# A change to a kernel

A Trainium2 kernel in raw Bass. Each change is traced through the code before it is run; then its result is given, and at the end why.

## The inputs

From the reference program:

~~~python
D_MODEL = 1024
BATCH = 1
SEQ = 1024
DEPTH = 1
DEC_BATCH = 1
DEC_SEQ = 1024
PAST_LEN = 128
N_HEADS_A = 8
HEAD_DIM_A = 64
DILATED_CONFIGS = ((128, 1), (512, 4), (2048, 16))
N_HEADS_B = 8
Q_LORA_RANK = 256
KV_LORA_RANK = 128
QK_NOPE_DIM = 64
QK_ROPE_DIM = 32
V_HEAD_DIM = 64
WIDTH_A = N_HEADS_A * HEAD_DIM_A
WIDTH_B = N_HEADS_B * V_HEAD_DIM
MIX_WIDTH = WIDTH_A + WIDTH_B
IN_PROJ_WIDTH = 3 * WIDTH_A + Q_LORA_RANK + KV_LORA_RANK + QK_ROPE_DIM
D_FF = 2816
CONV_WIDTH = 3
ROPE_THETA = 10000.0
EPS = 1e-6
Q_BLOCK = 128
NEG = -1e30
kernel_name = "hymba_dilated_mla_convffn_encoder"
_drawn_inputs = setup_inputs
def setup_inputs(seed: int = 0) -> dict:
    key = jax.random.key(seed)
    ks = jax.random.split(key, 20)
    f32 = jnp.float32
    def w(k, shape, fan_in):
        return jax.random.normal(k, shape, f32) * (fan_in ** -0.5)
    def gain(k, shape):
        return 1.0 + 0.1 * jax.random.normal(k, shape, f32)
    return {
        "x_prompt": jax.random.normal(ks[0], (BATCH, SEQ, D_MODEL), f32),
        "x_sample": jax.random.normal(ks[1], (DEC_BATCH, DEC_SEQ, D_MODEL), f32),
        "g_attn": gain(ks[2], (DEPTH, D_MODEL)),
        "w_in": w(ks[3], (DEPTH, D_MODEL, IN_PROJ_WIDTH), D_MODEL),
        "g_q_lora": gain(ks[4], (DEPTH, Q_LORA_RANK)),
        "w_uq": w(ks[5], (DEPTH, Q_LORA_RANK, N_HEADS_B * (QK_NOPE_DIM + QK_ROPE_DIM)), Q_LORA_RANK),
        "g_kv_lora": gain(ks[6], (DEPTH, KV_LORA_RANK)),
        "w_ukv": w(ks[7], (DEPTH, KV_LORA_RANK, N_HEADS_B * (QK_NOPE_DIM + V_HEAD_DIM)), KV_LORA_RANK),
        "g_out_a": gain(ks[8], (DEPTH, WIDTH_A)),
        "g_out_b": gain(ks[9], (DEPTH, WIDTH_B)),
        "w_o": w(ks[10], (DEPTH, MIX_WIDTH, D_MODEL), MIX_WIDTH),
        "g_ffn": gain(ks[11], (DEPTH, D_MODEL)),
        "w_up": w(ks[12], (DEPTH, D_MODEL, 2 * D_FF), D_MODEL),
        "w_conv": w(ks[13], (DEPTH, CONV_WIDTH, 2 * D_FF), CONV_WIDTH),
        "b_conv": 0.02 * jax.random.normal(ks[14], (DEPTH, 2 * D_FF), f32),
        "w_down": w(ks[15], (DEPTH, D_FF, D_MODEL), D_FF),
        "g_final": gain(ks[16], (D_MODEL,)),
    }
def setup_inputs(seed=0):
    import zlib
    import numpy as np
    out = dict(_drawn_inputs(seed))
    spreads = {}
    factors = {'b_conv': 5.052}
    for name, (base, spread) in spreads.items():
        noise = np.random.default_rng([zlib.crc32(name.encode()), seed]).standard_normal(out[name].shape)
        drawn = base * np.exp(spread * noise) if base else spread * noise
        out[name] = __import__('jax').numpy.asarray(drawn.astype(out[name].dtype))
    for name, factor in factors.items():
        out[name] = (out[name] * factor).astype(out[name].dtype)
    return out
~~~

## The kernel

This version passes the check below. Parts that the changes do not touch are left out, as marked.

~~~python
from contextlib import ExitStack
import concourse.bass as bass
from concourse import mybir
ALU = mybir.AluOpType
ACT = mybir.ActivationFunctionType
AXX = mybir.AxisListType.X
F32 = mybir.dt.float32
F32R = mybir.dt.float32r
BF16 = mybir.dt.bfloat16
P = 128
N_SEQ = 2
S = 1024
D = 1024
NT = S // P
NK = D // P
HEADS = 8
HA = 64
ROT = 32
HB = HA + ROT
WA = HEADS * HA
RQ, RKV = 256, 128
RC = RQ + RKV
F = 2816
NCH = F // (2 * P)
COL = 256
EPS = 1e-6
NEG_HUGE = -1e30
MASK_W = 2 * S - P
SCALE_A = float(HA) ** -0.5
SCALE_B = float(HB) ** -0.5
U_C, U_QK, U_V = 2, 4, 2
U_IN = U_C + U_QK + U_V
U_O = D // COL
U_ALL = U_IN + U_O
KV_COLS = RKV + ROT
EV_SEQ = (U_ALL - U_C) * NT
ROT_SEQ = (2 + U_QK) * NT
PHASES = 6
ENGINES = 4
LO_CREDIT = 2
EV_CREDIT = 4
YA_CREDIT = 2
ONE = 1
def encoder_kernel(nc: bass.Bass, x_seqs, g_attn, w_in, g_q, w_uq, g_kv, w_ukv, g_out, w_o, g_ffn,
                   w_up, conv_wb, w_down, g_final, ident, stack_ident, cos_a, sin_a, cos_b, sin_b,
                   log_count, out):
    with ExitStack() as ctx:
        used = set()
        def place(name, shape, dt, offset_kb):
            return nc.alloc_sbuf_tensor_at(name, shape, dt, offset=BASE + int(offset_kb * 1024))
        def sem(name):
            return ctx.enter_context(nc.semaphore(name))
        BASE = 16512
        R_O, R_C, R_Q, R_X, R_REST = 3.5, 35.5, 67.5, 131.5, 195.5
# ... lines 55 to 70 left out
        w_hi = [place(f"w_hi{i}", [P, NK, COL], F32R, R_O + 16 * i) for i in range(2)]
        w_lo = [place(f"w_lo{i}", [P, NK, COL], F32R, R_O + 16 * i + 8) for i in range(2)]
# ... lines 73 to 80 left out
        wst = place("wst", [P, NK, COL], F32, R_Q + 48)
# ... lines 82 to 115 left out
        NUQ, NUKV = HEADS * HB, HEADS * 2 * HA
# ... lines 117 to 124 left out
        x1 = place("x1", [P, NT, D], F32, R_C)
# ... lines 126 to 129 left out
        wost = place("wost", [P, NK, COL], F32, R_REST)
        gout = place("gout", [P, D], F32, R_REST + 8)
        xn = [place(f"xn{i}", [P, D], F32, R_X + 16 + 4 * i) for i in range(2)]
        gffn = place("gffn", [P, D], F32, R_X + 24)
# ... lines 134 to 145 left out
        pair = [ctx.enter_context(nc.psum_tensor(f"pair{i}", [P, 2 * 512], F32)) for i in range(4)]
        def bank(i):
            return pair[i // 2][:, 512 * (i % 2):512 * (i % 2) + 512]
        s_phase, s_passed = sem("phase_ended"), sem("wait_passed")
        s_idn, s_const, s_eps = sem("identity_landed"), sem("constants_landed"), sem("eps_set")
        s_x = [sem(f"x_tile_landed{i}") for i in range(2)]
        s_inw, s_gin, s_wst, s_whi, s_wlo = sem("input_tables_landed"), sem("input_gain_landed"), sem("w_unit_landed"), sem("w_hi_split"), sem("w_lo_split")
        s_ss, s_std, s_rs, s_xn = sem("squares_summed"), sem("rms_ready"), sem("rrms_ready"), sem("tile_normalised")
        s_tr, s_ahi, s_alo = sem("tile_transposed"), sem("act_hi_split"), sem("act_lo_split")
        s_mm, s_eva, s_evd = sem("unit_product_ready"), sem("unit_evicted_by_act"), sem("unit_evicted_by_dve")
        s_css, s_cstd, s_crs, s_cn = sem("c_squares"), sem("c_rms"), sem("c_rrms"), sem("c_normalised")
        s_ctr, s_chi, s_clo, s_rot = sem("c_transposed"), sem("c_hi_split"), sem("c_lo_split"), sem("rotary_products")
        s_bw, s_bhi, s_blo = sem("b_weights_landed"), sem("b_weights_hi"), sem("b_weights_lo")
        s_bmm, s_bea, s_bed = sem("b_product_ready"), sem("b_evicted_by_act"), sem("b_evicted_by_dve")
        s_logc = sem("log_count_landed")
        s_st = {n: sem(f"head_{n}_staged") for n in "qkv"}
        s_sc, s_max, s_nm, s_pr = sem("scores_ready"), sem("row_max"), sem("minus_max_ready"), sem("probs_ready")
        s_pt, s_pthi, s_ptlo = sem("probs_transposed"), sem("pt_hi_split"), sem("pt_lo_split")
        s_pv, s_ot, s_rden = sem("pv_ready"), sem("ot_evicted"), sem("rden_ready")
        s_mi, s_mihi, s_mid = sem("misc_bank_filled"), sem("misc_hi_split"), sem("misc_bank_free")
        s_vhi, s_vlo = sem("v_hi_split"), sem("v_lo_split")
        s_x1 = [sem(f"residual_landed{i}") for i in range(3)]
        s_og, s_gf2 = sem("output_gain_landed"), sem("mlp_gain_landed")
        s_ust = [sem(f"mlp_slot_landed{i}") for i in range(3)]
        s_cw = [sem(f"conv_taps_landed{b}") for b in range(4)]
        s_uhi, s_ulo = sem("mlp_w_hi_split"), sem("mlp_w_lo_split")
        s_up, s_ci, s_c0, s_cv = sem("up_ready"), sem("conv_middle"), sem("conv_left"), sem("conv_done")
        s_sg, s_h, s_hhi, s_hlo = sem("gate_silu"), sem("hidden_ready"), sem("hidden_hi"), sem("hidden_lo")
        s_dn, s_ya = sem("down_ready"), sem("down_added")
        s_uph, s_cih, s_th = sem("last_up_half_ready"), sem("conv_half_middle"), sem("conv_half_step")
        s_hp, s_hhip, s_hlop = sem("hidden_part_ready"), sem("hidden_part_hi"), sem("hidden_part_lo")
        s_warm = sem("table_loaded")
        s_gf, s_out = sem("final_gain_landed"), sem("output_written")
        block = ctx.enter_context(nc.Block())
        def await_(eng, semaphore, value):
            eng.wait_ge(semaphore, value)
            eng.sem_inc(s_passed, 1)
        def end(eng):
            eng.drain().then_inc(s_phase, 1)
        BODY = [(0, 3, "round", 3), (0, 4, "osum", 0), (0, 5, "round", 0), (0, 6, "osum", 1),
                (0, 7, "round", 1), (1, 0, "osum", 2), (1, 1, "round", 2), (1, 2, "osum", 3)]
        FIRST = 7
        PART = 3 * P
        H = S // 2
        HEAD0 = (0, 2, 3, 1)
        def steps(n, left):
            m = n * 8 + (FIRST if left else FIRST - 3)
            for off, t, use, a in BODY:
                here = left >= (1 if a == 3 else 2) if use == "round" else True
                if here or left or not off:
                    yield off, t, use if here else None, a, m
                if here:
                    m = m + 1
        @block.sync
        def _(sp):
            def begin(s, ph):
                await_(sp, s_phase, s * (PHASES * ENGINES) + (ph * ENGINES + ONE))
            w_in_v = w_in.rearrange("(k p) n -> p k n", p=P)
            w_o_v = w_o.rearrange("(k p) n -> p k n", p=P)
# ... lines 205 to 208 left out
            def stage(h, src, dst, width, n):
                if n == "v":
                    sp.dma_start(dst[n][:], src[:, :, bass.ds(h * width, width)]).then_inc(s_st[n], 16)
                    return
                for i in range(2):
                    if width == HA:
                        to, t = dst[n][:, :, i * HA:(i + 1) * HA], slice(0, NT)
                    else:
                        t = slice(i * NT // 2, (i + 1) * NT // 2)
                        to = dst[n][:, t, :]
                    sp.dma_start(to, src[:, t, bass.ds(h * width, width)]).then_inc(s_st[n], 16)
            def load_first(row):
                sp.dma_start(xt[0][:], x_v[row]).then_inc(s_x[0], 16)
                sp.dma_start(gin[:], g_attn.partition_broadcast(P)).then_inc(s_gin, 16)
            def load_input_weights(row):
                sp.dma_start(wst[:], w_in_v[:, :, 3 * WA:3 * WA + RQ]).then_inc(s_wst, 16)
                sp.dma_start(xt[1][:], x_v[row + 1]).then_inc(s_x[1], 16)
                sp.dma_start(cosa[:], cos_a).then_inc(s_inw, 16)
                sp.dma_start(sina[:], sin_a).then_inc(s_inw, 16)
# ... lines 228 to 233 left out
            with sp.Fori(0, N_SEQ) as s:
                await_(sp, s_out, s * (16 * NT) + ONE)
                sp.dma_start(glora[:, 0:RQ], g_q.partition_broadcast(P)).then_inc(s_inw, 16)
                sp.dma_start(glora[:, RQ:RC], g_kv.partition_broadcast(P)).then_inc(s_inw, 16)
                for t in range(2, NT):
                    await_(sp, s_tr, s * (3 * NT) + t - 1)
                    sp.dma_start(xt[t % 2][:], x_v[s * NT + t]).then_inc(s_x[t % 2], 16)
                    if t in (2, 4, 6):
                        u = t // 2
                        await_(sp, s_wlo, s * U_ALL + u)
                        if u == 1:
                            sp.dma_start(wst[:, :, 0:KV_COLS], w_in_v[:, :, 3 * WA + RQ:3 * WA + RC + ROT]).then_inc(s_wst, 16)
                        else:
                            sp.dma_start(wst[:], w_in_v[:, :, (u - 2) * COL:(u - 1) * COL]).then_inc(s_wst, 16)
                with sp.Fori(2, U_QK + U_V) as j:
                    await_(sp, s_wlo, s * U_ALL + j + U_C)
                    sp.dma_start(wst[:], w_in_v[:, :, bass.ds(j * COL, COL)]).then_inc(s_wst, 16)
                for i, n in enumerate("qkv"):
                    await_(sp, s_evd, s * EV_SEQ + (2 * (i + 1) if i < 2 else 2 * i + 1) * NT + EV_CREDIT)
                    if n == "v":
                        sp.dma_start(logc[:], log_count).then_inc(s_logc, 16)
                    stage(0, va if n == "v" else qk[:, :, i * WA:(i + 1) * WA], st_a, HA, n)
                end(sp)
                def attention(mixer, src_q, src_k, src_v, dst, width):
                    n0 = s * (2 * HEADS) + mixer * HEADS
                    srcs = dict(q=(src_q, width), k=(src_k, width), v=(src_v, HA))
                    if mixer == 0:
                        await_(sp, s_mi, n0 * 8 + 4)
                    for n in "qk":
                        stage(1, srcs[n][0], dst, srcs[n][1], n)
                    if mixer == 0:
                        await_(sp, s_vlo, n0 + 1)
                    stage(1, srcs["v"][0], dst, srcs["v"][1], "v")
                    with sp.Fori(0, HEADS - 2) as h:
                        n = n0 + h
                        await_(sp, s_mi, n * 8 + (FIRST - 1))
                        stage(h + 2, srcs["q"][0], dst, srcs["q"][1], "q")
                        await_(sp, s_vlo, n + 2)
                        stage(h + 2, srcs["v"][0], dst, srcs["v"][1], "v")
                        await_(sp, s_mi, n * 8 + (FIRST + 1))
                        stage(h + 2, srcs["k"][0], dst, srcs["k"][1], "k")
                def heads_landed(mixer):
                    for n, k in (("q", 32), ("k", 32), ("v", 16)):
                        await_(sp, s_st[n], (s * (2 * HEADS) + (mixer + 1) * HEADS) * k)
                begin(s, 1)
                attention(0, qk, qk[:, :, WA:2 * WA], va, st_a, HA)
                heads_landed(0)
                sp.dma_start(uq_st[:], w_uq.rearrange("(k p) n -> p k n", p=P)).then_inc(s_bw, 16)
                sp.dma_start(ukv_st[:], w_ukv).then_inc(s_bw, 16)
                end(sp)
                begin(s, 2)
                end(sp)
                begin(s, 3)
                for n, k in (("q", 32), ("k", 32), ("v", 16)):
                    sp.sem_inc(s_st[n], k)
                for i in range(3):
                    sp.dma_start(x1[:, i, :], x_v[s * NT + i]).then_inc(s_x1[i], 16)
                sp.dma_start(gout[:], g_out.partition_broadcast(P)).then_inc(s_og, 16)
                attention(1, qb, kb, vb, st_b, HB)
                heads_landed(1)
                await_(sp, s_mi, (s * (2 * HEADS) + (2 * HEADS - 1)) * 8 + (FIRST - 3))
                await_(sp, s_vlo, s * (2 * HEADS) + 2 * HEADS)
                sp.dma_start(wost[:], w_o_v[:, :, 0:COL]).then_inc(s_wst, 16)
                end(sp)
                begin(s, 4)
                sp.dma_start(gffn[:], g_ffn.partition_broadcast(P)).then_inc(s_gf2, 16)
                for i in range(3, NT):
                    sp.dma_start(x1[:, i, :], x_v[s * NT + i]).then_inc(s_x1[i % 3], 16)
                with sp.Fori(1, U_O) as j:
                    await_(sp, s_wlo, s * U_ALL + j + U_IN)
                    sp.dma_start(wost[:], w_o_v[:, :, bass.ds(j * COL, COL)]).then_inc(s_wst, 16)
                def slot_free(u):
                    await_(sp, s_ulo, s * (6 * NCH) + u - 2)
                def load_up(b, c, slot):
                    col = (b % 2) * F + (b // 2) * P
                    sp.dma_start(ust[slot][:].rearrange("p (k n) -> p k n", k=NK),
                                 w_up_v[:, :, bass.ds(c * (2 * P) + col, P)]).then_inc(s_ust[slot], 16)
                def load_taps(b, c):
                    sp.dma_start(cw[b][:], conv_wb[:, bass.ds(c * 16 + 4 * b, 4)]).then_inc(s_cw[b], 16)
                def load_down(f, c, slot):
                    sp.dma_start(ust[slot][:], w_down[bass.ds(c * (2 * P) + f * P, P), :]).then_inc(s_ust[slot], 16)
                await_(sp, s_xn, s * (4 * NT) + 2 * NT)
                for b in range(3):
                    load_up(b, 0, b % 3)
                    load_taps(b, 0)
                end(sp)
                begin(s, 5)
                slot_free(3)
                load_up(3, 0, 0)
                load_taps(3, 0)
                sp.dma_start(gfin[:], g_final.partition_broadcast(P)).then_inc(s_gf, 16)
                with sp.Fori(0, NCH - 1) as c:
                    for k, what in enumerate(("u0", "d0", "d1", "u1", "u2", "u3")):
                        slot_free(c * 6 + 4 + k)
                        if what[0] == "u":
                            b = int(what[1])
                            load_up(b, c + 1, (4 + k) % 3)
                            await_(sp, s_cv, (s * NCH + c) * 4 + b + 1)
                            load_taps(b, c + 1)
                        else:
                            load_down(int(what[1]), c, (4 + k) % 3)
                load_first(s * (-NT) + NT)
                for f in range(2):
                    slot_free(6 * NCH - 2 + f)
                    load_down(f, NCH - 1, (6 * NCH - 2 + f) % 3)
                await_(sp, s_up, (s * NCH + NCH) * 4)
                load_input_weights(s * (-NT) + NT)
                for t in range(NT):
                    await_(sp, s_xn, s * (4 * NT) + 3 * NT + t + 1)
                    sp.dma_start(out_v[s * NT + t], x1[:, t, :]).then_inc(s_out, 16)
                end(sp)
            sp.wait_ge(s_out, N_SEQ * 16 * NT + ONE)
            for t in range(2):
                sp.wait_ge(s_x[t], 16 * (N_SEQ * NT // 2 + 1))
            sp.wait_ge(s_gin, 16 * (N_SEQ + 1))
            sp.wait_ge(s_wst, 16 * (N_SEQ * U_ALL + 1))
            sp.wait_ge(s_inw, 16 * (N_SEQ * 4 + 2))
        @block.tensor
        def _(pe):
            def product(dst, passes):
                n = len(passes)
                for i, (lhs, rhs) in enumerate(passes):
                    mm = pe.matmul(dst, lhs, rhs, start=(i == 0), stop=(i == n - 1))
                return mm
            def transpose_tile(src, dst):
                for k in range(NK):
                    tr = pe.transpose(dst[:, k * P:(k + 1) * P], src[:, k * P:(k + 1) * P], idn[:])
                tr.then_inc(s_tr, 1)
            def unit(t, whi, wlo, n, dst, at_hi, at_lo):
                tok = slice(t * P, (t + 1) * P)
                passes = []
                for k in range(NK):
                    passes += [(at_hi[:, k, tok], whi[:, k, 0:n]), (at_hi[:, k, tok], wlo[:, k, 0:n]),
                               (at_lo[:, k, tok], whi[:, k, 0:n])]
                product(dst[:, 0:n], passes).then_inc(s_mm, 1)
            pe.wait_ge(s_idn, 16)
            with pe.Fori(0, N_SEQ) as s:
                def c_transposed(tc):
                    pe.wait_ge(s_cn, s * NT + tc + 1)
                    if tc >= 1:
                        pe.wait_ge(s_clo, s * NT + tc)
                    for k in range(3):
                        tr = pe.transpose(bank(6)[:, k * P:(k + 1) * P], cr[tc % 2][:, k * P:(k + 1) * P], idn[:])
                    tr.then_inc(s_ctr, 1)
# ... lines 378 to 401 left out
                def first_rounds(src_q, src_k, rows, ready=None):
                    for i, r in enumerate(HEAD0):
                        if ready and i in (0, 2):
                            pe.wait_ge(ready[0], ready[1 + i // 2])
                        src = src_q if r < 2 else src_k
                        if i == 2:
                            pe.wait_ge(s_clo, s * NT + NT)
                        for k in range(4):
                            tr = pe.transpose(bank(4 + i)[0:rows, k * P:(k + 1) * P], src[:, 4 * (r % 2) + k, 0:rows], idn[:])
                        tr.then_inc(s_mi, 1)
# ... lines 412 to 419 left out
                    def scores(e, t):
                        q = slice(t * P, (t + 1) * P)
                        for half in range(2):
                            k = slice(half * 512, half * 512 + 512)
                            mm = product(pair[t % 2][:, k], score_passes(e, q, k))
                        mm.then_inc(s_sc, 1)
                    def round_(r, m, heads_staged):
                        pe.wait_ge(s_mid, m + ONE)
                        if r % 2 == 0:
                            pe.wait_ge(s_st["q" if r < 2 else "k"], heads_staged * 32)
                        (prep_q if r < 2 else prep_k)(r % 2)
# ... lines 431 to 444 left out
                    def osum(n, g, m):
                        pe.wait_ge(s_ot, n * 4 + (g + 1 + ONE))
                        pe.wait_ge(s_mid, m + ONE)
                        for i in range(2):
                            mm = pe.matmul(bank(7)[:, i * HA:(i + 1) * HA], ot[:, i * P:(i + 1) * P], stk[:],
                                           start=True, stop=True)
                        mm.then_inc(s_mi, 1)
# ... lines 452 to 498 left out
                def prep(dst_rows, src):
                    def go(half):
                        for i in range(4):
                            tr = pe.transpose(bank(7)[0:dst_rows, i * P:(i + 1) * P], src[:, 4 * half + i, :], idn[:])
                        tr.then_inc(s_mi, 1)
                    return go
# ... lines 505 to 536 left out
                def up_half(b, half):
                    tok = slice(half * H, half * H + H)
                    passes = []
                    for k in range(NK):
                        passes += [(wu_hi[b][:, k, :], at2_hi[:, k, tok]), (wu_hi[b][:, k, :], at2_lo[:, k, tok]),
                                   (wu_lo[b][:, k, :], at2_hi[:, k, tok])]
                    return product(pair[b % 2][:, tok], passes)
                def up(b, c, first, last=False):
                    K = (s * NCH + c) * 4 + b
# ... lines 546 to 556 left out
                def mlp_input(t):
                    pe.wait_ge(s_xn, s * (4 * NT) + 2 * NT + t + 1)
                    if t >= 2:
                        pe.wait_ge(s_alo, s * (3 * NT) + 2 * NT + t - 1)
                    transpose_tile(xn[t % 2], pair[2 + t % 2])
                def wo_input(t):
                    pe.wait_ge(s_xn, s * (4 * NT) + NT + t + 1)
                    if t == 1:
                        pe.wait_ge(s_mid, s * (16 * HEADS) + (16 * HEADS + ONE))
                    if t >= 2:
                        pe.wait_ge(s_alo, s * (3 * NT) + NT + t - 1)
                    transpose_tile(xn[t % 2], pair[2 + t % 2])
# ... lines 569 to 610 left out
                def next_chunk(c, last):
                    up(0, c, False)
                    down(c - 1, False)
                    for b in range(1, 4):
                        up(b, c, False, last)
# ... lines 616 to 621 left out
        def _(act):
            def squares(src, n_cols, junk_buf, col, done, j0=0):
                act.activation(junk_buf[:, j0:j0 + n_cols], src, ACT.Square, accum_out=ss[:, col:col + 1]).then_inc(done, 1)
            def rms(col, n, n_cols, done, inc=True):
                op = act.activation(sd[:, col:col + n], ss[:, col:col + n], ACT.Sqrt, bias=eps[:, 0:1], scale=1.0 / n_cols)
                if inc:
                    op.then_inc(done, 1)
            def act_hi(t, src, idx, at_hi):
                act.wait_ge(s_tr, idx + 1)
                act.copy(at_hi[:, :, t * P:(t + 1) * P], src[:].rearrange("p (k n) -> p k n", k=NK)).then_inc(s_ahi, 1)
            def load_table(func):
                act.activation(warm[:], eps[:], func).then_inc(s_warm, 1)
            act.wait_ge(s_eps, 1)
            def tile_stats(t, s):
                act.wait_ge(s_x[t % 2], s * (16 * NT // 2) + 16 * (t // 2 + 1))
                squares(xt[t % 2][:], D, junk, 2 * t, s_ss)
                act.wait_ge(s_ss, s * (4 * NT) + t + 1)
                rms(2 * t, 1, D, s_std)
            def unit_hi(i, src, dst):
                act.wait_ge(s_wst, (i + 1) * 16)
                act.copy(dst, src).then_inc(s_whi, 1)
            load_table(ACT.Sqrt)
            tile_stats(0, 0)
            unit_hi(0, wst[:], wc_hi[0][:])
            tile_stats(1, 0)
            with act.Fori(0, N_SEQ) as s:
                xb = s * (4 * NT)
                tb = s * (3 * NT)
                def w_split(u, src, dst):
                    unit_hi(s * U_ALL + u, src, dst)
                def stats(t):
                    tile_stats(t, s)
                def c_hi(tc):
                    act.wait_ge(s_ctr, s * NT + tc + 1)
                    act.copy(ct_hi[:, :, tc * P:(tc + 1) * P],
                             bank(6)[:, 0:3 * P].rearrange("p (k n) -> p k n", k=3)).then_inc(s_chi, 1)
# ... lines 658 to 660 left out
                for t in range(NT):
                    if t + 1 < NT:
                        act_hi(t + 1, pair[2], tb + t + 1, at_hi)
                    if t + 2 < NT:
                        stats(t + 2)
                    c = cr[t % 2]
                    if t >= 2:
                        act.wait_ge(s_ctr, s * NT + t - 1)
                    act.wait_ge(s_mm, s * (U_ALL * NT) + 2 * t + 1)
                    act.copy(c[:, 0:RQ], bank(2 * t % 4)[:, 0:RQ]).then_inc(s_eva, 1)
                    act.wait_ge(s_mm, s * (U_ALL * NT) + 2 * t + 2)
                    act.copy(c[:, RQ:RC + ROT], bank((2 * t + 1) % 4)[:, 0:KV_COLS]).then_inc(s_eva, 1)
                    act.wait_ge(s_eva, s * (U_C * NT) + 2 * t + 2)
                    squares(c[:, 0:RQ], RQ, junk, 16 + 2 * t, s_css)
                    squares(c[:, RQ:RC], RKV, junk, 17 + 2 * t, s_css, RQ)
                    act.wait_ge(s_css, s * (2 * NT) + 2 * t + 2)
                    rms(16 + 2 * t, 1, RQ, s_cstd)
                    rms(17 + 2 * t, 1, RKV, s_cstd)
                    if t in (3, 5):
                        w_split(t // 2 + 1, wst[:], w_hi[t // 2 - 1][:])
                    if t >= 1:
                        c_hi(t - 1)
                with act.Fori(0, U_QK // 2) as j:
                    for e in range(2):
                        act.wait_ge(s_mm, s * (U_ALL * NT) + j * (2 * NT) + (U_C + e + 1) * NT)
                        w_split(j * 2 + 4 + e, wst[:], w_hi[e][:])
                c_hi(NT - 1)
                end(act)
                def attention(mixer, hi_q, hi_k, v2, ot, prob, st, scale, pt_hi, v_first, between, near_end):
                    n0 = s * (2 * HEADS) + mixer * HEADS
                    def prob_tile(e, n, t):
                        act.wait_ge(s_nm, n * 8 + t + 1)
                        act.activation(prob[t % 2][:], pair[t % 2][:], ACT.Exp, bias=nm[:, t % 4:t % 4 + 1],
                                       scale=scale, accum_out=den[:, e, t:t + 1]).then_inc(s_pr, 1)
                    def round_(r, m, e):
                        act.wait_ge(s_mi, m + 1)
                        (hi_q if r < 2 else hi_k)(e, r % 2)
                    def v_split(e, heads_staged):
                        act.wait_ge(s_st["v"], heads_staged * 16)
                        act.copy(v2[e][:, :, 0:HA], st["v"][:]).then_inc(s_vhi, 1)
                    def first_round(i, r):
                        act.wait_ge(s_mi, n0 * 8 + i + 1)
                        (hi_q if r < 2 else hi_k)(0, r % 2, bank(4 + i))
                    def evict(n, g):
                        act.wait_ge(s_pv, n * 4 + g + 1)
                        act.copy(ot[:], bank(6)[:, 0:2 * P]).then_inc(s_ot, 1)
                    def next_probs(e, n, t, left):
                        if t + 1 < NT:
                            prob_tile(e, n, t + 1)
                        elif left:
                            prob_tile(1 - e, n + 1, 0)
                    def step(n, t):
                        for hb in range(2):
                            act.wait_ge(s_pt, n * 16 + 2 * t + hb + 1)
                            act.copy(pt_hi[t // 2 % 2][:, 4 * hb:4 * hb + 4, t % 2 * P:(t % 2 + 1) * P],
                                     bank(4 + hb).rearrange("p (k n) -> p k n", k=4)).then_inc(s_pthi, 1)
# ... lines 717 to 732 left out
                    for i, r in enumerate(HEAD0):
                        first_round(i, r)
                    act.copy(v2[0][:, :, 0:HA], v_first).then_inc(s_vhi, 1)
                    prob_tile(0, n0, 0)
                    for t in range(3):
# ... lines 738 to 746 left out
                def hi_of(dst, rows):
                    def go(e, half, src=bank(7)):
                        act.copy(dst[e][0:rows, half * 512:half * 512 + 512], src[0:rows, :]).then_inc(s_mihi, 1)
                    return go
                load_table(ACT.Exp)
                act.wait_ge(s_st["v"], s * (2 * HEADS * 16) + 16)
                def b_weights_hi():
                    act.wait_ge(s_bw, (s * 2 + 2) * 16)
                    act.copy(uq_hi[:], uq_st[:]).then_inc(s_bhi, 1)
                    act.copy(ukv_hi[:], ukv_st[:]).then_inc(s_bhi, 1)
# ... lines 757 to 767 left out
                def o_stats(t):
                    act.activation(junk2[:, 0:WA], o[:, t, 0:WA], ACT.Square, accum_out=ss[:, 2 * t:2 * t + 1])
                    act.activation(junk2[:, WA:D], o[:, t, WA:D], ACT.Square, accum_out=ss[:, 2 * t + 1:2 * t + 2]).then_inc(s_ss, 1)
                    act.wait_ge(s_ss, xb + NT + t + 1)
                    rms(2 * t, 2, WA, s_std)
                load_table(ACT.Exp)
                def first_o_stats():
                    act.wait_ge(s_mid, (s * (2 * HEADS) + (2 * HEADS - 1)) * 8 + (FIRST - 3 + 1 + ONE))
                    o_stats(0)
# ... lines 777 to 789 left out
                def split(u3, slot, dst):
                    act.wait_ge(s_ust[slot], (s * (2 * NCH) + u3) * 16)
                    act.copy(dst, ust[slot][:]).then_inc(s_uhi, 1)
                def split_up(b, c_next, u3, slot):
                    split(u3, slot, wu_hi[b][:].rearrange("p k n -> p (k n)"))
                for b in range(2):
                    split_up(b, 0, 1, b)
                def x1_stats(t, base):
                    squares(x1[:, t, :], D, junk2 if base == 2 * NT else junk3, 2 * t, s_ss)
                    act.wait_ge(s_ss, xb + base + t + 1)
                    rms(2 * t, 1, D, s_std)
# ... lines 801 to 808 left out
                def conv(b, c):
                    K = (s * NCH + c) * 4 + b
                    act.wait_ge(s_up, K + 1)
                    act.wait_ge(s_cw[b], (s * NCH + c + 1) * 16)
                    dst = cg if b % 2 == 0 else cv
                    if b == 3:
                        act.wait_ge(s_hlo, (s * NCH + c) * 2 + (1 + ONE))
                    if b == 1:
                        act.wait_ge(s_hlo, (s * NCH + c) * 2 + ONE)
                    act.activation(dst[:], pair[b % 2][:], ACT.Identity, bias=cw[b][:, 3:4], scale=cw[b][:, 1:2]).then_inc(s_ci, 1)
                def conv_half(c, half):
                    K = (s * NCH + c) * 4 + 3
                    tok = slice(half * H, half * H + H)
                    if half == 0:
                        act.wait_ge(s_uph, s + 1)
                        act.wait_ge(s_cw[3], (s * NCH + c + 1) * 16)
                        act.wait_ge(s_hlo, (s * NCH + c) * 2 + (1 + ONE))
                    else:
                        act.wait_ge(s_up, K + 1)
                    act.activation(cv[:, tok], pair[1][:, tok], ACT.Identity, bias=cw[3][:, 3:4],
                                   scale=cw[3][:, 1:2]).then_inc(s_cih if half == 0 else s_ci, 1)
                def silu(f, c):
                    act.wait_ge(s_cv, (s * NCH + c) * 4 + 2 * f + 1)
                    act.activation(cg[:], cg[:], ACT.Silu).then_inc(s_sg, 1)
                def hidden_hi(f, c):
                    act.wait_ge(s_h, (s * NCH + c) * 2 + f + 1)
                    act.copy(h_hi[f][:], cv[:]).then_inc(s_hhi, 1)
                def chunk(c, first, last):
                    def next_up(b, k):
                        if not last:
                            split_up(b, c + 1, c * 2 + (4 + k) // 3 + 1, (4 + k) % 3)
# ... lines 840 to 879 left out
        def _(dve):
            def normalise(dst, src, gain, col, idx, halves=1):
                dve.wait_ge(s_std, idx + 1)
                dve.reciprocal(rs[:, col:col + halves], sd[:, col:col + halves]).then_inc(s_rs, 1)
                dve.wait_ge(s_rs, idx + 1)
                w = D // halves
                for i in range(halves):
                    c = slice(i * w, (i + 1) * w)
                    op = dve.scalar_tensor_tensor(dst[:, c], src[:, c], rs[:, col + i:col + i + 1], gain[:, c], ALU.mult, ALU.mult)
                op.then_inc(s_xn, 1)
            def act_lo(t, src, idx, at_hi, at_lo):
                dve.wait_ge(s_ahi, idx + 1)
                tok = slice(t * P, (t + 1) * P)
                dve.tensor_tensor(at_lo[:, :, tok], src[:].rearrange("p (k n) -> p k n", k=NK),
                                  at_hi[:, :, tok].bitcast(F32), ALU.subtract).then_inc(s_alo, 1)
            def rotate(dst, src, cos, sin, heads, width, ta, tb_, idx, done):
                h = width // 2
                bc = lambda a, n: a.unsqueeze(1).to_broadcast([P, heads, n])
                dve.tensor_tensor(ta, src, bc(cos, width), ALU.mult)
                dve.tensor_tensor(tb_[:, :, 0:h], src[:, :, h:width], bc(sin[:, 0:h], h), ALU.mult)
                dve.tensor_tensor(tb_[:, :, h:width], src[:, :, 0:h], bc(sin[:, h:width], h), ALU.mult).then_inc(s_rot, 1)
                dve.wait_ge(s_rot, idx + 1)
                dve.tensor_tensor(dst, ta, tb_, ALU.add).then_inc(done, 1)
# ... lines 903 to 907 left out
            def unit_lo(i, src, hi, lo):
                dve.wait_ge(s_whi, i + 1)
                dve.tensor_tensor(lo, src, hi.bitcast(F32), ALU.subtract).then_inc(s_wlo, 1)
            def first_tile(t, s):
                if t == 0:
                    dve.wait_ge(s_gin, (s + 1) * 16)
                normalise(xt[t][:], xt[t][:], gin[:], 2 * t, s * (4 * NT) + t)
# ... lines 915 to 918 left out
            with dve.Fori(0, N_SEQ) as s:
                xb = s * (4 * NT)
                tb = s * (3 * NT)
                def w_split(u, src, hi, lo):
                    unit_lo(s * U_ALL + u, src, hi, lo)
                def xnorm(t):
                    normalise(xt[t % 2][:], xt[t % 2][:], gin[:], 2 * t, xb + t)
                def c_lo(tc):
                    dve.wait_ge(s_chi, s * NT + tc + 1)
                    tok = slice(tc * P, (tc + 1) * P)
                    dve.tensor_tensor(ct_lo[:, :, tok], bank(6)[:, 0:3 * P].rearrange("p (k n) -> p k n", k=3),
                                      ct_hi[:, :, tok].bitcast(F32), ALU.subtract).then_inc(s_clo, 1)
                act_lo(0, pair[2], tb, at_hi, at_lo)
                w_split(1, wst[:, :, 0:KV_COLS], wc_hi[1][:], wc_lo[1][:])
                dve.wait_ge(s_inw, (s + 1) * 64)
                for t in range(NT):
                    if t + 1 < NT:
                        act_lo(t + 1, pair[2], tb + t + 1, at_hi, at_lo)
                    if t + 2 < NT:
                        xnorm(t + 2)
                    c = cr[t % 2]
                    q0 = 16 + 2 * t
                    dve.wait_ge(s_cstd, s * (2 * NT) + 2 * t + 2)
                    dve.reciprocal(rs[:, q0:q0 + 2], sd[:, q0:q0 + 2]).then_inc(s_crs, 1)
                    dve.wait_ge(s_crs, s * NT + t + 1)
                    dve.scalar_tensor_tensor(c[:, 0:RQ], c[:, 0:RQ], rs[:, q0:q0 + 1], glora[:, 0:RQ], ALU.mult, ALU.mult)
                    dve.scalar_tensor_tensor(c[:, RQ:RC], c[:, RQ:RC], rs[:, q0 + 1:q0 + 2], glora[:, RQ:RC], ALU.mult, ALU.mult)
                    rotate(krot[:, t, :].unsqueeze(1), c[:, RC:RC + ROT].unsqueeze(1), cosb[:, t, :], sinb[:, t, :], 1, ROT,
                           pra[t % 2][:, 0:ROT].unsqueeze(1), prb[t % 2][:, 0:ROT].unsqueeze(1), s * ROT_SEQ + t, s_cn)
                    if t in (3, 5):
                        w_split(t // 2 + 1, wst[:], w_hi[t // 2 - 1][:], w_lo[t // 2 - 1][:])
                    if t >= 1:
                        c_lo(t - 1)
                heads4 = lambda a: a.rearrange("p (h x) -> p h x", x=HA)
                with dve.Fori(0, U_QK // 2) as j:
                    for e in range(2):
                        for t in range(NT):
                            dve.wait_ge(s_mm, s * (U_ALL * NT) + j * (2 * NT) + (U_C + e) * NT + t + 1)
                            rotate(heads4(qk[:, t, bass.ds(j * (2 * COL) + e * COL, COL)]), heads4(bank(t % 4)[:, 0:COL]),
                                   cosa[:, t, :], sina[:, t, :], COL // HA, HA, heads4(pra[t % 2][:]), heads4(prb[t % 2][:]),
                                   s * ROT_SEQ + j * (2 * NT) + (e + 1) * NT + t, s_evd)
                        w_split(j * 2 + 4 + e, wst[:], w_hi[e][:], w_lo[e][:])
                for u in range(U_V):
                    for t in range(NT):
                        dve.wait_ge(s_mm, s * (U_ALL * NT) + (U_C + U_QK + u) * NT + t + 1)
                        dve.tensor_copy(va[:, t, u * COL:(u + 1) * COL], bank(t % 4)[:, 0:COL]).then_inc(s_evd, 1)
                c_lo(NT - 1)
                end(dve)
                def attention(mixer, lo_q, lo_k, v2, st, scale, pt_hi, pt_lo, v_first, between, near_end):
                    n0 = s * (2 * HEADS) + mixer * HEADS
                    def row_max(t, idx):
                        m, n = mx[:, t % 4:t % 4 + 1], nm[:, t % 4:t % 4 + 1]
                        sc = pair[t % 2][:]
                        if mixer == 0:
                            await_(dve, s_sc, idx + 1)
                            u0 = (NT - 1 - t) * P
                            dve.tensor_tensor_reduce(sc, sc, logc[:, u0:u0 + S], 1.0, -3e38, ALU.add, ALU.max, m).then_inc(s_max, 1)
                        else:
                            dve.wait_ge(s_sc, idx + 1)
                            dve.tensor_reduce(m, sc, AXX, ALU.max).then_inc(s_max, 1)
                        dve.wait_ge(s_max, idx + 1)
                        dve.tensor_scalar(n, m, -scale, None, ALU.mult).then_inc(s_nm, 1)
                    def round_(r, e, idx):
                        dve.wait_ge(s_mihi, idx + 1)
                        (lo_q if r < 2 else lo_k)(e, r % 2)
                    def v_split(e, idx):
                        dve.wait_ge(s_vhi, idx + 1)
                        dve.tensor_tensor(v2[e][:, :, HA:P], st["v"][:], v2[e][:, :, 0:HA].bitcast(F32), ALU.subtract).then_inc(s_vlo, 1)
                    def sums(e, g):
                        dve.reciprocal(rden[:, g % 2 * 2:g % 2 * 2 + 2], den[:, e, 2 * g:2 * g + 2]).then_inc(s_rden, 1)
                    def osum(e, n, g, col, m):
                        r2 = slice(g % 2 * 2, g % 2 * 2 + 2)
                        dve.wait_ge(s_mi, m + 1)
                        dve.wait_ge(s_rden, n * 4 + g + 1)
                        dve.tensor_tensor(o[:, 2 * g:2 * g + 2, bass.ds(col, HA)],
                                          bank(7)[:, 0:2 * HA].rearrange("p (i x) -> p i x", i=2),
                                          rden[:, r2].unsqueeze(2).to_broadcast([P, 2, HA]), ALU.mult).then_inc(s_mid, 1)
                    def step(n, t):
                        for hb in range(2):
                            dve.wait_ge(s_pthi, n * 16 + 2 * t + hb + 1)
                            dst = (slice(None), slice(4 * hb, 4 * hb + 4), slice(t % 2 * P, (t % 2 + 1) * P))
                            dve.tensor_tensor(pt_lo[t // 2 % 2][dst], bank(4 + hb).rearrange("p (k n) -> p k n", k=4),
                                              pt_hi[t // 2 % 2][dst].bitcast(F32), ALU.subtract).then_inc(s_ptlo, 1)
                    def body(e, n, col, left):
                        for off, t, use, a, m in steps(n, left):
# ... lines 1004 to 1019 left out
                    def first_round(i, r):
                        dve.wait_ge(s_mihi, n0 * 4 + i + 1)
                        (lo_q if r < 2 else lo_k)(0, r % 2, bank(4 + i))
# ... lines 1023 to 1027 left out
                    dve.wait_ge(s_vhi, n0 + 1)
                    dve.tensor_tensor(v2[0][:, :, HA:P], v_first, v2[0][:, :, 0:HA].bitcast(F32), ALU.subtract).then_inc(s_vlo, 1)
                    row_max(2, n0 * 8 + 2)
                    for t in range(3):
# ... lines 1032 to 1040 left out
                def lo_of(dst, hi, r0, r1):
                    def go(e, half, src=bank(7)):
                        c = slice(half * 512, half * 512 + 512)
                        dve.tensor_tensor(dst[e][r0:r1, c], src[r0:r1, :], hi[e][r0:r1, c].bitcast(F32),
                                          ALU.subtract).then_inc(s_mid, 1)
                    return go
                dve.wait_ge(s_logc, (s + 1) * 16)
                def b_weights_lo():
                    dve.wait_ge(s_bhi, s * 2 + 1)
                    dve.tensor_tensor(uq_lo[:], uq_st[:], uq_hi[:].bitcast(F32), ALU.subtract).then_inc(s_blo, 1)
                    dve.wait_ge(s_bhi, s * 2 + 2)
                    dve.tensor_tensor(ukv_lo[:], ukv_st[:], ukv_hi[:].bitcast(F32), ALU.subtract).then_inc(s_blo, 1)
                attention(0, lo_of(q2, q2, HA, P), lo_of(kll, khh, 0, P), v2_a, st_a, SCALE_A, pt_hi_a, pt_lo_a,
                          st_a["v"][:], b_weights_lo, lambda: None)
# ... lines 1055 to 1060 left out
                           s * ROT_SEQ + (1 + U_QK) * NT + t, s_bed)
                    dve.tensor_copy(by_head(kb[:, t, :], HB)[:, :, HA:HB], krot[:, t, :].unsqueeze(1).to_broadcast([P, HEADS, ROT]))
                    dve.wait_ge(s_bea, s * (2 * NT) + 2 * t + 2)
                    dve.tensor_copy(by_head(vb[:, t, :], HA), by_head(pair[2 + t % 2][:], 2 * HA)[:, :, HA:2 * HA]).then_inc(s_bed, 1)
                end(dve)
                def onorm(t):
                    if t >= 2:
                        dve.wait_ge(s_tr, tb + NT + t - 1)
                    normalise(xn[t % 2], o[:, t, :], gout, 2 * t, xb + NT + t, halves=2)
                def first_onorm():
                    dve.wait_ge(s_og, (s + 1) * 16)
                    onorm(0)
                attention(1, lo_of(ql, qh, 0, HB), lo_of(kl, kh, 0, HB), v2_b, st_b, SCALE_B, pt_hi_b, pt_lo_b,
                          vb[:, :, 0:HA], lambda: w_split(U_IN, wost[:], wo_hi[0][:], wo_lo[0][:]), first_onorm)
                onorm(1)
                end(dve)
                def add_unit(u, t):
                    if u == 0:
                        dve.wait_ge(s_x1[t % 3], (s * len(range(t % 3, NT, 3)) + t // 3 + 1) * 16)
                    dve.wait_ge(s_mm, s * (U_ALL * NT) + (U_IN + u) * NT + t + 1)
                    col = slice(u * COL, (u + 1) * COL)
                    dve.tensor_tensor(x1[:, t, col], bank(t % 4)[:, 0:COL], x1[:, t, col], ALU.add).then_inc(s_evd, 1)
                def split(u, slot, hi, lo):
                    dve.wait_ge(s_uhi, s * (6 * NCH) + u + 1)
                    dve.tensor_tensor(lo, ust[slot][:], hi.bitcast(F32), ALU.subtract).then_inc(s_ulo, 1)
                def split_up(b, u, slot):
                    split(u, slot, wu_hi[b][:].rearrange("p k n -> p (k n)"), wu_lo[b][:].rearrange("p k n -> p (k n)"))
                for t in range(NT):
                    act_lo(t, pair[2 + t % 2], tb + NT + t, at2_hi, at2_lo)
                    if t + 2 < NT:
                        onorm(t + 2)
                    if t >= 1:
                        add_unit(0, t - 1)
                    if t == 3:
                        w_split(U_IN + 1, wost[:], wo_hi[1][:], wo_lo[1][:])
                add_unit(0, NT - 1)
                w_split(U_IN + 2, wost[:], wo_hi[0][:], wo_lo[0][:])
                def xnorm2(t):
                    dve.wait_ge(s_tr, tb + (2 * NT + t - 1 if t >= 2 else 2 * NT))
                    normalise(xn[t % 2], x1[:, t, :], gffn, 2 * t, xb + 2 * NT + t)
# ... lines 1101 to 1105 left out
                for t in range(NT):
                    add_unit(2, t)
                dve.wait_ge(s_gf2, (s + 1) * 16)
                for t in range(NT):
                    add_unit(3, t)
# ... lines 1111 to 1119 left out
                def conv(b, c):
                    K = (s * NCH + c) * 4 + b
                    buf, u = (cg if b % 2 == 0 else cv), pair[b % 2]
                    dve.wait_ge(s_ci, K + 1)
                    dve.scalar_tensor_tensor(buf[:, 1:S], u[:, 0:S - 1], cw[b][:, 0:1], buf[:, 1:S], ALU.mult, ALU.add).then_inc(s_c0, 1)
                    dve.wait_ge(s_c0, K + 1)
                    dve.scalar_tensor_tensor(buf[:, 0:S - 1], u[:, 1:S], cw[b][:, 2:3], buf[:, 0:S - 1], ALU.mult, ALU.add).then_inc(s_cv, 1)
                def hidden(f, c):
                    i = (s * NCH + c) * 2 + f
                    dve.wait_ge(s_sg, i + 1)
                    dve.wait_ge(s_cv, (s * NCH + c) * 4 + 2 * f + 2)
                    dve.tensor_tensor(cv[:], cg[:], cv[:], ALU.mult).then_inc(s_h, 1)
                    dve.wait_ge(s_hhi, i + 1)
                    dve.tensor_tensor(h_lo[f][:], cv[:], h_hi[f][:].bitcast(F32), ALU.subtract).then_inc(s_hlo, 1)
                def hidden_halves(c):
                    K = (s * NCH + c) * 4 + 3
# ... lines 1136 to 1154 left out
                def add_down(t, c):
                    dve.wait_ge(s_dn, (s * NCH + c) * NT + t + 1)
                    dve.tensor_tensor(x1[:, t, :], pair[2 + t % 2][:], x1[:, t, :], ALU.add).then_inc(s_ya, 1)
                def chunk(c, first, last):
                    def next_up(b, k):
                        if not last:
                            split_up(b, c * 6 + 4 + k, (4 + k) % 3)
# ... lines 1162 to 1199 left out
    def rotary(width):
        half = width // 2
        inv = (np.float32(10000.0) ** (-np.arange(half, dtype=np.float32) * np.float32(2.0 / width))).astype(np.float32)
        ang = np.arange(S, dtype=np.float32)[:, None] * inv[None, :]
        cos, sin = np.cos(ang).astype(np.float32), np.sin(ang).astype(np.float32)
        per_tile = lambda a: np.ascontiguousarray(a.reshape(NT, P, width).transpose(1, 0, 2))
        return per_tile(np.concatenate([cos, cos], 1)), per_tile(np.concatenate([-sin, sin], 1))
# ... lines 1207 to 1215 left out
def kernel(x_prompt, x_sample, g_attn, w_in, g_q_lora, w_uq, g_kv_lora, w_ukv, g_out_a, g_out_b, w_o,
# ... lines 1217 to 1232 left out
    for name, v in arrays.items():
        arrays[name] = v = a(v)
        args[name] = nc.dram_tensor(f"in_{name}", v.shape, mybir.dt.from_np(v.dtype), kind="ExternalInput").ap()
    args["out"] = nc.dram_tensor("out_y", (N_SEQ * S, D), F32, kind="ExternalOutput").ap()
# ... lines 1237 to 1241 left out
~~~

## The check

Each version is built for the chip and then run in the instruction-level simulator with its race detector on. The run must end, and the outputs must be finite and agree with the reference within bounds. A version can fail by a data race, a semaphore race, a deadlock, NaN or inf, wrong values, a read of memory that it has not written, or a refusal by the build. The simulator fills memory that was never written with NaN and refuses most reads of bytes that still belong to an earlier tile. The race detector takes semaphore waits and drains, with what follows from them, as order. Queue order serves between TensorE's matmuls and transposes, except in the row-tile case below; on another engine it does not order a compute instruction's write after an earlier compute instruction's read, whatever the distance. It also counts as data races, when nothing orders them, two engines on one PSUM bank and 32-partition quadrant, reads included; two matmuls from different row tiles of one tiling mode into one bank and quadrant; and two Pool instructions in which different Q7 cores both read or both write the same 16 partitions, the cores being counted from each operand's start partition. A wait on an engine's compute instruction covers its earlier compute instructions. Most reads of SBUF or PSUM bytes last written under another tensor's name are refused, padding included.

## Change 1, to the kernel above

~~~diff
--- before.py
+++ after.py
@@ -174,7 +174,7 @@
         s_dn, s_ya = sem("down_ready"), sem("down_added")
         s_uph, s_cih, s_th = sem("last_up_half_ready"), sem("conv_half_middle"), sem("conv_half_step")
         s_hp, s_hhip, s_hlop = sem("hidden_part_ready"), sem("hidden_part_hi"), sem("hidden_part_lo")
-        s_warm = sem("table_loaded")
+        s_warm, s_whp = sem("table_loaded"), sem("w_hi_half_split")
         s_gf, s_out = sem("final_gain_landed"), sem("output_written")
         block = ctx.enter_context(nc.Block())
         def await_(eng, semaphore, value):
@@ -296,10 +296,12 @@
                 sp.dma_start(wost[:], w_o_v[:, :, 0:COL]).then_inc(s_wst, 16)
                 end(sp)
                 begin(s, 4)
-                sp.dma_start(gffn[:], g_ffn.partition_broadcast(P)).then_inc(s_gf2, 16)
+                await_(sp, s_wlo, s * U_ALL + (U_IN + 1))
+                sp.dma_start(wost[:], w_o_v[:, :, COL:2 * COL]).then_inc(s_wst, 16)
                 for i in range(3, NT):
                     sp.dma_start(x1[:, i, :], x_v[s * NT + i]).then_inc(s_x1[i % 3], 16)
-                with sp.Fori(1, U_O) as j:
+                sp.dma_start(gffn[:], g_ffn.partition_broadcast(P)).then_inc(s_gf2, 16)
+                with sp.Fori(2, U_O) as j:
                     await_(sp, s_wlo, s * U_ALL + j + U_IN)
                     sp.dma_start(wost[:], w_o_v[:, :, bass.ds(j * COL, COL)]).then_inc(s_wst, 16)
                 def slot_free(u):
@@ -676,8 +678,11 @@
                     act.wait_ge(s_css, s * (2 * NT) + 2 * t + 2)
                     rms(16 + 2 * t, 1, RQ, s_cstd)
                     rms(17 + 2 * t, 1, RKV, s_cstd)
-                    if t in (3, 5):
-                        w_split(t // 2 + 1, wst[:], w_hi[t // 2 - 1][:])
+                    if t in (3, 6):
+                        act.wait_ge(s_wst, (s * U_ALL + t // 3 + 2) * 16)
+                        act.copy(w_hi[t // 3 - 1][:, 0:NK // 2], wst[:, 0:NK // 2]).then_inc(s_whp, 1)
+                    if t in (4, 7):
+                        act.copy(w_hi[t // 3 - 1][:, NK // 2:NK], wst[:, NK // 2:NK]).then_inc(s_whi, 1)
                     if t >= 1:
                         c_hi(t - 1)
                 with act.Fori(0, U_QK // 2) as j:
@@ -945,8 +950,15 @@
                     dve.scalar_tensor_tensor(c[:, RQ:RC], c[:, RQ:RC], rs[:, q0 + 1:q0 + 2], glora[:, RQ:RC], ALU.mult, ALU.mult)
                     rotate(krot[:, t, :].unsqueeze(1), c[:, RC:RC + ROT].unsqueeze(1), cosb[:, t, :], sinb[:, t, :], 1, ROT,
                            pra[t % 2][:, 0:ROT].unsqueeze(1), prb[t % 2][:, 0:ROT].unsqueeze(1), s * ROT_SEQ + t, s_cn)
-                    if t in (3, 5):
-                        w_split(t // 2 + 1, wst[:], w_hi[t // 2 - 1][:], w_lo[t // 2 - 1][:])
+                    if t in (3, 4, 6, 7):
+                        i, k = t // 3 - 1, slice(0, NK // 2) if t % 3 == 0 else slice(NK // 2, NK)
+                        if t % 3 == 0:
+                            dve.wait_ge(s_whp, s * 2 + i + 1)
+                        else:
+                            dve.wait_ge(s_whi, s * U_ALL + U_C + i + 1)
+                        op = dve.tensor_tensor(w_lo[i][:, k], wst[:, k], w_hi[i][:, k].bitcast(F32), ALU.subtract)
+                        if t % 3:
+                            op.then_inc(s_wlo, 1)
                     if t >= 1:
                         c_lo(t - 1)
                 heads4 = lambda a: a.rearrange("p (h x) -> p h x", x=HA)
~~~

### Trace

1. Hunks in order.
 - Hunk 1 adds the semaphore `s_whp`.
 - Hunk 2 (sync, phase 4) moves the load of output unit 1 into `wost` ahead of the x1 loads, with its own await on `s_wlo`. It moves the `gffn` load behind the x1 loads and starts the loop at j = 2.
 - Hunk 3 (ACT, phase 0) replaces the hi splits at t = 3 and 5 by half copies at t = 3, 4 and 6, 7. It touches `wst`, `w_hi[0..1]`, `s_wst`, `s_whp`, `s_whi`.
 - Hunk 4 (DVE, phase 0) splits the lo subtraction over the same four trips. It touches `wst`, `w_hi[0..1]`, `w_lo[0..1]`, `s_whp`, `s_whi`, `s_wlo`.

2. Hunk 1. One more semaphore joins roughly a hundred names; the Trainium skill gives 256 per core. Its only increment is ACT's half copy and its only wait is DVE's.

3. Hunk 2, counts. U_IN = 8, U_O = 4, U_ALL = 12. The new await is `s_wlo` >= 12s+9, which is met when unit 8 is split by `w_split(U_IN, wost[:], ...)` inside mixer 1. The old loop at j = 1 awaited 12s+8+1, the same number. The remaining trips await 12s+10 and 12s+11 and load columns 512 and 768. Static `COL:2*COL` is columns 256 to 511, as j = 1 gave. Four `s_wst` increments per sequence remain for the output weights, one of them from phase 3, so the final 16*(24+1) holds. `s_passed` gets 1+2 increments, as the old loop's three trips gave.

4. Can the early wost load overwrite unit 8 while it is read? DVE's `unit_lo` waits on `s_whi` before subtracting, so `s_wlo` = 12s+9 covers both ACT's read and DVE's read. `begin(s, 4)` comes before it too. No overlap. Could the new await stall the x1 loads for ever? DVE's unit 8 split is issued in phase 3, before DVE's `end(dve)` there; unit 8's load was issued by sync in phase 3. The value is reached without phase 4 work.

5. The late `gffn` load. `gffn` sits at R_X+24 KiB, above the two `xn` tiles that end at R_X+24. Its load moves later by five DMA issues with no wait among them. DVE waits on `s_gf2` >= 16(s+1) between `add_unit(2, t)` and `add_unit(3, t)`, and the load precedes the j = 2 await in sync's order, so DVE's wait does not depend on anything behind itself. A later write cannot meet an earlier reader sooner. Closed.

6. Hunk 3, numbers. At t = 3, t//3 = 1: wait `s_wst` >= (12s+3)*16, copy into `w_hi[0]`. The old `unit_hi` with u = 2 waited (12s+2+1)*16, equal. At t = 6, t//3 = 2: wait (12s+4)*16, `w_hi[1]`, unit 3. At t = 4 the index is 0 and at t = 7 it is 1, so the second halves go to the same buffers. Blocks 0:4 and 4:8 cover all eight k blocks. `s_whi` gains one at t = 4 and one at t = 7, giving 12s+3 and 12s+4, where the old code gave them at t = 3 and 5. Unit 4 then waits in its old way.

7. Does the second half copy at t = 4 lack a wait for `wst`? ACT passed the wait at t = 3 and `wst` can be refilled only after sync's await at t = 6 with u = 3: `s_wlo` >= 12s+3. That value now appears only with DVE's second half at t = 4, behind `s_whi` >= 12s+3. So both ACT halves and both DVE halves have been read. For unit 3 the next refill is the loop at j = 2, awaiting 12s+4, which comes from DVE at t = 7 behind `s_whi` 12s+4. Closed.

8. Hunk 4, numbers. t = 3: i = 0, wait `s_whp` >= 2s+1. t = 4: wait `s_whi` >= 12s+2+0+1 = 12s+3. t = 6: i = 1, `s_whp` >= 2s+2. t = 7: `s_whi` >= 12s+4. ACT increments `s_whp` twice per sequence, so s = 1 needs 3 and 4, matching. The tuple expression binds `i` to t//3-1 and `k` to the conditional slice. `s_wlo` rises only at t = 4 and 7 (`t % 3` = 1). A wait on it covers the first half, an earlier instruction of the same engine.

9. Does the delay of `s_wlo` close a cycle through sync? Sync at t = 6 issues x tile 6 first, after `s_tr` >= 24s+5, and only then awaits `s_wlo` >= 12s+3. DVE at t = 4 does `act_lo(5)`, `xnorm(6)`, the c work, then the half. `xnorm(6)` needs ACT `stats(6)` at ACT's t = 4, which needs tile 6, already issued. Tile 7 is issued after that await; ACT's `stats(7)` and DVE's `xnorm(7)` are at t = 5, after both engines' t = 4 halves. No cycle. At t = 6 ACT waits for unit 3, which sync issues after 12s+3, reached at t = 4; tile 7 is not needed before that issue. Both engines can reach it.

10. Neighbours at t = 3: the ACT copy follows `rms` and precedes `c_hi(2)`; the DVE half follows `rotate` and precedes `c_lo(2)`. DVE's wait is met by an ACT instruction placed before ACT's wait for the transposed c of tile 2, while PE's c transpose needs only `s_cn` and `s_clo` from earlier DVE work. No stall loop.

11. Reuse of `w_hi[0]`: unit 4's ACT copy waits on `s_mm` for unit 2's eight products and on `s_wst` for unit 4, whose load followed `s_wlo` 12s+4; DVE's halves on unit 2 are therefore behind it. The tensor engine's waits on `s_whi` or `s_wlo` lie in omitted lines; either value now follows both halves, and unit 2's products come after the 16 products counted for units 0 and 1 per sequence, so a wait placed there is not needed by trips 4 to 7.

12. Operands: ACT reads F32 SBUF and writes F32R SBUF; DVE reads F32 and a bitcast view and writes F32R. The halves are [P, 4, 256] views with the trailing dimension left whole, all from partition 0, so no quadrant mismatch arises. No new name holds bytes; every byte read was written as `wst` or `w_hi`.

13. Weighing. Nothing found is left open. The riskiest access is ACT's unguarded second half read of `wst` at t = 4 and 7; it is closed by the await on `s_wlo` before each refill together with the increment moved to the second DVE half. Forecast: the version passes.

Verdict before the run: it passes the check (chance of passing: 92 in 100).

### Result

The version failed with a semaphore race.

~~~text
SemaphoreRace: DVE (I-11373) waits for semaphore $155 residual_landed0 >= 32, which can be met by SP (I-530) (incremented it to 32) and also by SP (I-533) (incremented it to 48): on hardware the wait may pass after either.
~~~

## Trying a fix

DVE's wait for `residual_landed0` >= 32 is `add_unit(0, 3)` in sequence 0. The semaphore serves tiles 0, 3 and 6: SP's I-530 is tile 3's load, raising it to 32, and I-533 is tile 6's, raising it to 48. No wait separates the two loads, and tile 6's does not wait for DVE. Before change 1, unit 9's `wost` load came behind all x1 loads; DVE's `w_split(U_IN + 1, ...)` at t = 3 waits for ACT's copy of it, so all had landed before this wait. Hunk 2 put that load in front. `residual_landed1` has the same slip with tiles 4 and 7. The repair must let no uncounted increment meet a wait. One semaphore per tile does so, keeps the new load order and holds back no issue.

~~~diff
--- before.py
+++ after.py
@@ -165,5 +165,5 @@
         s_mi, s_mihi, s_mid = sem("misc_bank_filled"), sem("misc_hi_split"), sem("misc_bank_free")
         s_vhi, s_vlo = sem("v_hi_split"), sem("v_lo_split")
-        s_x1 = [sem(f"residual_landed{i}") for i in range(3)]
+        s_x1 = [sem(f"residual_landed{i}") for i in range(NT)]
         s_og, s_gf2 = sem("output_gain_landed"), sem("mlp_gain_landed")
         s_ust = [sem(f"mlp_slot_landed{i}") for i in range(3)]
@@ -300,5 +300,5 @@
                 sp.dma_start(wost[:], w_o_v[:, :, COL:2 * COL]).then_inc(s_wst, 16)
                 for i in range(3, NT):
-                    sp.dma_start(x1[:, i, :], x_v[s * NT + i]).then_inc(s_x1[i % 3], 16)
+                    sp.dma_start(x1[:, i, :], x_v[s * NT + i]).then_inc(s_x1[i], 16)
                 sp.dma_start(gffn[:], g_ffn.partition_broadcast(P)).then_inc(s_gf2, 16)
                 with sp.Fori(2, U_O) as j:
@@ -1089,5 +1089,5 @@
                 def add_unit(u, t):
                     if u == 0:
-                        dve.wait_ge(s_x1[t % 3], (s * len(range(t % 3, NT, 3)) + t // 3 + 1) * 16)
+                        dve.wait_ge(s_x1[t], (s + 1) * 16)
                     dve.wait_ge(s_mm, s * (U_ALL * NT) + (U_IN + u) * NT + t + 1)
                     col = slice(u * COL, (u + 1) * COL)
~~~

Each tile semaphore rises by 16 once per sequence, and DVE waits for 16(s+1). The next sequence's load follows the phase ends, hence DVE's wait, so no other increment can meet it. Phase 3 already uses indices 0 to 2. Five more semaphores should fit. The remaining risks are a left-out line that uses the old three-way counts, or another order that the earlier load position supplied; neither is visible in the printed lines. Chance of passing: 90 in 100.

The patched version passed the check.

The run confirms that the race is gone and that the left-out lines do not depend on the three-way counts; the patched version was not run on a chip. The patch cures the fault for every tile, `residual_landed1` included, and keeps the early `wost` load at the price of five semaphores. "so all had landed" rests on queue order and on a left-out ACT call, which the try did not mark as likely.

## Why change 1 failed

The rule comes from the Trainium skill's DMA page: with two DMAs in flight on one semaphore, a wait that counts only the first can pass before the first has landed; the page's advice is one semaphore per in-flight slot. On a chip the engines that finish tile 6 early could fill the count while others still owe tile 3, and DVE could add onto stale partitions (not run).

What protected the lines before was the later `wost` load on the same queue. Each of its increments is a strongly ordered write, behind the earlier writes of its own DMA engine. That makes the old order sound for loads spread over all 16 engines. That the detector counts this order is inferred from the results.

The trace in hindsight. Steps 3 to 5 cover the hunk at fault, but no step visited the waits of `add_unit`. Step 4 tested only buffer reuse of `wost` and whether the x1 loads stall. Step 5 noted five DMA issues without a wait among them and used that only for `gffn`. Its count is also short: the `gffn` load now follows the new await, the `wost` load and the five x1 loads, which is six issues and one wait. The trace took a moved load to keep all its order, since its own await value and count were unchanged.

Asking what unit 1's landing had implied for the x1 loads issued before it would have shown the lost order. The lines to compare were `s_x1[i % 3]`, the wait in `add_unit` and the place of `w_split(U_IN + 1, ...)` at t == 3.

Step 13's forecast is therefore false, and so is its choice of ACT's second half read of `wst` as the riskiest access: the fault was never among the things found. The counts in steps 3, 6 and 8 agree with the code. The patched version leaves the lines of those steps as they were and passed.

To carry over. When a DMA issue is moved ahead of others on its queue, list the waits on its completion that had also covered those others. For any semaphore that several of the overtaken DMAs share, check each wait that counts only some of them: an increment it does not count must be ordered after the wait or after the counted increments, or else all of them must be ordered before the wait, as they were here before the change.
